# A change to a kernel

A Trainium2 kernel in Tile. Each change is traced through the code before it is run; then its result is given, and at the end why.

## The inputs

From the reference program:

~~~python
D_MODEL = 1024
BATCH = 1
SEQ = 2048
DEPTH = 1
GRID_W = 64
ATTN_HEADS = 8
HEAD_DIM = 64
ATTN_WIDTH = ATTN_HEADS * HEAD_DIM
WIN_ROWS = 8
WIN_COLS = 16
Q_COLS = 16
BAND_COLS = 2 * WIN_COLS
CONV_WIDTH = D_MODEL - ATTN_WIDTH
CONV_K = 31
IN_WIDTH = 3 * ATTN_WIDTH + 2 * CONV_WIDTH
N_EXPERTS = 16
EC_CAPACITY_FACTOR = 2
EXPERT_FF = 2048
NORM_EPS = 1e-6
kernel_name = "hybrid_natten_conformer_ec_moe_encoder"
_drawn_inputs = setup_inputs
def setup_inputs(seed: int = 0) -> dict:
    key = jax.random.key(seed)
    ks = jax.random.split(key, 20)
    f32 = jnp.float32
    nrm = lambda k, shape, scale: jax.random.normal(k, shape, f32) * scale
    gain = lambda k, shape: 1.0 + 0.02 * jax.random.normal(k, shape, f32)
    return {
        "x": jax.random.normal(ks[0], (BATCH, SEQ, D_MODEL), f32),
        "norm1_g": gain(ks[1], (DEPTH, D_MODEL)),
        "w_in": nrm(ks[2], (DEPTH, D_MODEL, IN_WIDTH), D_MODEL ** -0.5),
        "rpb": nrm(ks[3], (DEPTH, ATTN_HEADS, 2 * WIN_ROWS - 1, 2 * WIN_COLS - 1), 0.02),
        "conv_w": nrm(ks[4], (DEPTH, CONV_K, CONV_WIDTH), CONV_K ** -0.5),
        "conv_b": nrm(ks[5], (DEPTH, CONV_WIDTH), 0.02),
        "conv_ln_g": gain(ks[6], (DEPTH, CONV_WIDTH)),
        "conv_ln_b": nrm(ks[7], (DEPTH, CONV_WIDTH), 0.02),
        "attn_out_g": gain(ks[8], (DEPTH, ATTN_WIDTH)),
        "conv_out_g": gain(ks[9], (DEPTH, CONV_WIDTH)),
        "w_out": nrm(ks[10], (DEPTH, D_MODEL, D_MODEL), (2 * DEPTH * D_MODEL) ** -0.5),
        "norm2_g": gain(ks[11], (DEPTH, D_MODEL)),
        "w_router": nrm(ks[12], (DEPTH, D_MODEL, N_EXPERTS), D_MODEL ** -0.5),
        "w_gate": nrm(ks[13], (DEPTH, N_EXPERTS, D_MODEL, EXPERT_FF), D_MODEL ** -0.5),
        "w_up": nrm(ks[14], (DEPTH, N_EXPERTS, D_MODEL, EXPERT_FF), D_MODEL ** -0.5),
        "w_down": nrm(ks[15], (DEPTH, N_EXPERTS, EXPERT_FF, D_MODEL), (2 * DEPTH * EXPERT_FF) ** -0.5),
        "final_g": gain(ks[16], (D_MODEL,)),
    }
def setup_inputs(seed=0):
    import zlib
    import numpy as np
    out = dict(_drawn_inputs(seed))
    spreads = {}
    factors = {'norm1_g': 2.822,
     'rpb': 5.79,
     'conv_b': 3.305,
     'conv_ln_g': 4.918,
     'conv_ln_b': 5.644,
     'attn_out_g': 5.829,
     'conv_out_g': 5.747,
     'norm2_g': 5.831,
     'final_g': 2.859}
    for name, (base, spread) in spreads.items():
        noise = np.random.default_rng([zlib.crc32(name.encode()), seed]).standard_normal(out[name].shape)
        drawn = base * np.exp(spread * noise) if base else spread * noise
        out[name] = __import__('jax').numpy.asarray(drawn.astype(out[name].dtype))
    for name, factor in factors.items():
        out[name] = (out[name] * factor).astype(out[name].dtype)
    return out
~~~

## The kernel

This version passes the check below.

~~~python
from contextlib import ExitStack
import concourse.bass as bass
import concourse.tile as tile
from concourse import bass_utils, mybir
from concourse.masks import make_identity
from concourse._compat import with_exitstack
F32 = mybir.dt.float32
F32R = mybir.dt.float32r
BF16 = mybir.dt.bfloat16
I32 = mybir.dt.int32
AF = mybir.ActivationFunctionType
ALU = mybir.AluOpType
AX = mybir.AxisListType
P = 128
T = 2048
D = 1024
H = 8
E = 16
FF = 2048
CAP = 256
EPS = 1e-6
NEG = -1.0e30
BIG = 1024.0
EULER = 2.718281828459045
N_SLOTS = 22
PT_DVE = 2
POOL_LO = 1
LAG = 12
RG = [(0, 0, 12), (1, 4, 16), (1, 12, 16), (2, 20, 12)]
RV_ROWS = [12, 16, 12]
CB = [(0, 0, 24), (1, 8, 32), (1, 24, 32), (2, 40, 24)]
CV_COLS = [24, 32, 24]
TB_OFF = [0, 1920, 960]
TB_W = 3200
V_AT = [0, 16, 24, 8]
PV_G1, PV_CW, PV_CB, PV_OG = 0, 8, 132, 136
PV_N = 144
C_ONES, C_TRI, C_IOTA, C_BASE, C_AUX = 0, 128, 256, 512, 528
C_N = 528 + 32
@with_exitstack
def kernel_body(
    ctx: ExitStack,
    tc: tile.TileContext,
    x: bass.AP,
    xT: bass.AP,
    w_in: bass.AP,
    tb: bass.AP,
    pv: bass.AP,
    rows: bass.AP,
    w_router: bass.AP,
    w_out: bass.AP,
    w_gate: bass.AP,
    w_up: bass.AP,
    w_down: bass.AP,
    cst: bass.AP,
    out: bass.AP,
    dbg=None,
):
    nc = tc.nc
    dbg = dbg or {}
    ctx.enter_context(tc.manual_schedule())
    const = ctx.enter_context(tc.tile_pool(name="const", bufs=1))
    dram = ctx.enter_context(tc.tile_pool(name="dram", bufs=1, space=bass.MemoryType.DRAM))
    psum = ctx.enter_context(tc.tile_pool(name="psum", bufs=8, space=bass.MemoryType.PSUM))
    tiny = ctx.enter_context(tc.tile_pool(name="tiny", bufs=4))
    sm = ctx.enter_context(tc.tile_pool(name="sm", bufs=8))
    big = ctx.enter_context(tc.tile_pool(name="big", bufs=N_SLOTS))
    counter = [0]
    def uid(s):
        counter[0] += 1
        return f"{s}{counter[0]}"
    def slot(shape, dt=F32):
        return big.tile(shape, dt, tag="s", name=uid("s"))
    def e2(shape, dt=F32):
        return sm.tile(shape, dt, tag="e2", name=uid("e"))
    def col(n=1, dt=F32, tag="c"):
        return tiny.tile([P, n], dt, tag=f"{tag}{n}", name=uid("c"))
    def bank(shape, dt=F32):
        return psum.tile(shape, dt, tag="b", name=uid("b"))
    pe = [None]
    def mm(o, l, r, start, stop):
        pe[0] = nc.tensor.matmul(o, l, r, start=start, stop=stop)
    def tr(o, i, idt):
        pe[0] = nc.tensor.transpose(o, i, idt)
    def load(dst, src):
        i = nc.sync.dma_start(dst, src)
        tc.add_manual_dep(
            i.ins, pe[0].ins.name, mybir.DependencyInfo(mybir.DependencyClass.Sync, mybir.DependencyReason.DATA),
            reason="load order",
        )
    def mm3(o, lh, ll, rh, rl, start, stop):
        mm(o, lh, rh, start, False)
        mm(o, lh, rl, False, False)
        mm(o, ll, rh, False, stop)
    def split(hi, lo, src):
        nc.scalar.activation(hi, src, AF.Copy)
        nc.vector.tensor_tensor(lo, src, hi.bitcast(F32), op=ALU.subtract)
    ident = const.tile([P, P], F32, name="ident")
    make_identity(nc, ident)
    pv_sb = const.tile([P, PV_N], F32, tag="pv", name="pv_sb")
    nc.sync.dma_start(pv_sb, pv)
    ones = const.tile([P, 2], F32, name="ones")
    nc.vector.memset(ones, 1.0)
    nhalf = const.tile([P, 8], F32, name="nhalf")
    nc.gpsimd.memset(nhalf, -0.5)
    euler = const.tile([P, E], F32, name="euler")
    nc.gpsimd.memset(euler, EULER)
    def rsqrt_mean(ss, n, k=1):
        a = col(k)
        nc.vector.tensor_scalar(a, ss, 1.0 / n, EPS, op0=ALU.mult, op1=ALU.add)
        r = col(k)
        nc.gpsimd.tensor_tensor(out=r, in0=a, in1=nhalf[:, :k], op=ALU.pow)
        return r
    qh_scr = dram.tile([H * 64, T], F32R, name="qh_scr")
    ql_scr = dram.tile([H * 64, T], F32R, name="ql_scr")
    kh_scr = dram.tile([H * 64, T], F32R, name="kh_scr")
    kl_scr = dram.tile([H * 64, T], F32R, name="kl_scr")
    v_scr = dram.tile([H, 4, 64, 8, 64], F32, name="v_scr")
    dw_scr = dram.tile([4, P, 4, 512], F32, name="dw_scr")
    y_scr = dram.tile([4, P, 4, 512], F32, name="y_scr")
    acc = dram.tile([T, D], F32, name="acc")
    h2_scr = dram.tile([T, D], F32, name="h2_scr")
    hT = []
    def load_xT(c):
        ts_ = []
        for dh in range(2):
            t = slot([P, 4, 512])
            nc.sync.dma_start(
                t, xT[dh * 512 : (dh + 1) * 512, c * 512 : (c + 1) * 512].rearrange("(a p) t -> p a t", p=P)
            )
            ts_.append(t)
        return ts_
    def load_x(c):
        ts_ = []
        for hf in range(2):
            t = slot([P, 2, D])
            r0 = c * 512 + hf * 256
            nc.sync.dma_start(t, x[r0 : r0 + 256, :].rearrange("(a p) d -> p a d", p=P))
            ts_.append(t)
        return ts_
    def norm_scale(xs):
        ms = col(4, tag="ms")
        for j in range(4):
            t = xs[j // 2][:, j % 2, :]
            nc.scalar.activation(t, t, AF.Square, accum_out=ms[:, j : j + 1])
        return rsqrt_mean(ms, D, 4)
    def spread(r):
        rb = bank([P, 512])
        for j in range(4):
            tr(rb[:, j * P : (j + 1) * P], r[:, j : j + 1].to_broadcast([P, P]), ident)
        return rb
    def norm_apply(c, xt, rb):
        parts = [(slot([P, 4, 512], F32R), slot([P, 4, 512], F32R)) for _ in xt]
        def rest(k):
            dh, bs = k // 2, slice(2 * (k % 2), 2 * (k % 2) + 2)
            hi, lo = parts[dh]
            eng = nc.gpsimd if k == POOL_LO and c else nc.vector
            eng.tensor_tensor(out=lo[:, bs], in0=xt[dh][:, bs], in1=hi[:, bs].bitcast(F32), op=ALU.subtract)
        for k in range(4):
            dh, b = divmod(k, 2)
            v = xt[dh]
            for a in range(2 * b, 2 * b + 2):
                g = pv_sb[:, PV_G1 + dh * 4 + a : PV_G1 + dh * 4 + a + 1]
                nc.vector.scalar_tensor_tensor(v[:, a, :], v[:, a, :], g, rb, op0=ALU.mult, op1=ALU.mult)
            bs = slice(2 * b, 2 * b + 2)
            nc.scalar.activation(parts[dh][0][:, bs], v[:, bs], AF.Copy)
            if k:
                rest(k - 1)
        rest(3)
        hT.append(parts)
    def load_w(*cols):
        raw = const.tile([P, 8, 256], F32, tag="ab", name=uid("raw"))
        n = 256 // len(cols)
        for s, f0 in enumerate(cols):
            nc.sync.dma_start(
                raw[:, :, s * n : (s + 1) * n], w_in[:, f0 : f0 + n].rearrange("(d p) f -> p d f", p=P)
            )
        return raw
    def split_w(raw, s, eng=None):
        w = slot([P, 2, 8, P], F32R)
        v = raw[:, :, s * P : (s + 1) * P]
        nc.scalar.activation(w[:, 0], v, AF.Copy)
        (eng or nc.gpsimd).tensor_tensor(out=w[:, 1], in0=v, in1=w[:, 0].bitcast(F32), op=ALU.subtract)
        return w
    def proj(ps, w, c, permute=False):
        for d in range(8):
            rh, rl = hT[c][d // 4][0][:, d % 4, :], hT[c][d // 4][1][:, d % 4, :]
            if permute:
                rh = rh.rearrange("p (r b c) -> p b r c", r=8, b=4)
                rl = rl.rearrange("p (r b c) -> p b r c", r=8, b=4)
            mm3(ps, w[:, 0, d, :], w[:, 1, d, :], rh, rl, d == 0, d == 7)
    fill, later = [], []
    now, credit = [0], [0.0]
    def pump(t):
        now[0] += t
        credit[0] += t
        while fill and credit[0] >= fill[0][0]:
            cost, f = fill.pop(0)
            credit[0] -= cost
            f()
        if not fill:
            credit[0] = 0.0
        while later and later[0][0] <= now[0]:
            later.pop(0)[1]()
    def conv_block(i, u, parts):
        a = slot([P, T])
        tap_w = lambda k: pv_sb[:, PV_CW + i * 31 + k : PV_CW + i * 31 + k + 1]
        def first(s, e):
            nc.vector.tensor_scalar(
                a[:, s:e], u[:, s:e], tap_w(15), pv_sb[:, PV_CB + i : PV_CB + i + 1], op0=ALU.mult, op1=ALU.add
            )
        def tap(k, s, e):
            sh = k - 15
            s, e = max(s, -sh), min(e, T - max(0, sh))
            nc.vector.scalar_tensor_tensor(
                a[:, s:e], u[:, s + sh : e + sh], tap_w(k), a[:, s:e], op0=ALU.mult, op1=ALU.add
            )
        def to_tokens(b):
            ps = bank([P, 4, P])
            for j in range(4):
                tr(ps[:, j, :], a[:, (b * 4 + j) * P : (b * 4 + j + 1) * P], ident)
            st = e2([P, 4, P])
            nc.scalar.activation(st, ps, AF.Copy)
            nc.scalar.dma_start(dw_scr[b, :, :, i * P : (i + 1) * P], st)
        def finish():
            for b in range(4):
                later.append((now[0] + LAG + 4 * b, lambda b=b: to_tokens(b)))
        def steps(s, e):
            cost = 0.07 + (e - s) / 938
            q = [(cost / 2, lambda: first(s, e))]
            return q + [(cost, lambda k=k: tap(k, s, e)) for k in range(31) if k != 15]
        qs = [steps(s, e) for s, e in parts]
        qs[-1].append((0, finish))
        return qs
    def a_or_g(w, c):
        ps = bank([P, 512])
        proj(ps, w, c)
        return ps
    def gate_a(i, u, wa, wg, c, between=None):
        pg = a_or_g(wg, c)
        sg = e2([P, 512])
        nc.scalar.activation(sg, pg, AF.Sigmoid)
        if between:
            between()
        pa = a_or_g(wa, c)
        nc.vector.tensor_tensor(u[:, c * 512 : (c + 1) * 512], pa, sg, op=ALU.mult)
    def q_part(b, w, c):
        ps = bank([P, 512])
        proj(ps, w, c, permute=True)
        hi, lo = e2([P, 512], F32R), e2([P, 512], F32R)
        nc.scalar.activation(hi, ps, AF.Copy, scale=0.125)
        nc.vector.scalar_tensor_tensor(lo, ps, 0.125, hi.bitcast(F32), op0=ALU.mult, op1=ALU.subtract)
        cs = slice(c * 512, (c + 1) * 512)
        nc.sync.dma_start(qh_scr[b * P : (b + 1) * P, cs].bitcast(F32), hi.bitcast(F32))
        nc.sync.dma_start(ql_scr[b * P : (b + 1) * P, cs].bitcast(F32), lo.bitcast(F32))
    def k_part(b, w, c):
        ps = bank([P, 512])
        proj(ps, w, c)
        hi, lo = e2([P, 512], F32R), e2([P, 512], F32R)
        split(hi, lo, ps)
        cs = slice(c * 512, (c + 1) * 512)
        nc.sync.dma_start(kh_scr[b * P : (b + 1) * P, cs].bitcast(F32), hi.bitcast(F32))
        nc.sync.dma_start(kl_scr[b * P : (b + 1) * P, cs].bitcast(F32), lo.bitcast(F32))
    def v_part(hh, wh, wl, t):
        c, j = divmod(t, 4)
        ps = bank([P, 256])
        for d in range(8):
            lh = hT[c][d // 4][0][:, d % 4, j * P : (j + 1) * P]
            ll = hT[c][d // 4][1][:, d % 4, j * P : (j + 1) * P]
            mm3(ps, lh, ll, wh[:, d, :], wl[:, d, :], d == 0, d == 7)
        st = e2([P, 4, 64])
        nc.scalar.activation(st, ps.rearrange("p (h d) -> p h d", h=4), AF.Copy)
        r0 = 2 * (t % 2)
        nc.scalar.dma_start(
            v_scr[hh * 4 : (hh + 1) * 4, r0 : r0 + 2, :, t // 2, :].rearrange("h r c d -> (r c) h d"), st
        )
    heads = {}
    tbs = {}
    def load_qk(h):
        qt = slot([P, T], F32R)
        hs = slice(h * 64, (h + 1) * 64)
        for scr, o in ((qh_scr, (h % 2) * 64), (ql_scr, (1 - h % 2) * 64)):
            load(qt[o : o + 64].bitcast(F32), scr[hs].bitcast(F32))
        kh = slot([P, T], F32R)
        load(kh.bitcast(F32), kh_scr[hs].bitcast(F32).unsqueeze(0).to_broadcast([2, 64, T]))
        heads[h] = [qt, kh, None, None]
    def load_kl(h):
        if h % 2 == 0:
            kl = slot([P, T], F32R)
            load(kl.bitcast(F32), kl_scr[h * 64 : (h + 2) * 64, :].bitcast(F32))
        else:
            kl = heads[h - 1][2]
        heads[h][2] = kl
    def load_v(h):
        vt = slot([P, 32, 64])
        for cb, (_, c0, ncol) in enumerate(CB):
            load(vt[: 4 * ncol, V_AT[cb] : V_AT[cb] + 8, :], v_scr[h, :, c0 : c0 + ncol])
        heads[h][3] = vt
    def load_tb(h):
        for k, (o, w) in enumerate(((0, TB_OFF[1]), (TB_OFF[1], TB_W - TB_OFF[1]))):
            t = slot([P, w])
            load(t, tb[h, :, o : o + w])
            tbs[h, k] = t
    jobs = [("a", 1), ("q", 2), ("q", 3), ("a", 2), ("k", 0), ("k", 1), ("a", 3), ("k", 2), ("k", 3), ("v", 0), ("v", 1)]
    ws, raws = {}, {}
    def fetch(n):
        kind, i = jobs[n]
        if kind == "a":
            raws[n] = load_w(2048 + i * P, 1536 + i * P)
        elif kind == "v":
            raws[n] = load_w(1024 + i * 256)
        elif i % 2 == 0:
            raws[n] = raws[n + 1] = load_w(512 * (kind == "k") + i * P)
    def prepare(n):
        kind, i = jobs[n]
        raw = raws.pop(n)
        if kind == "v":
            wh, wl = slot([P, 8, 256], F32R), slot([P, 8, 256], F32R)
            nc.scalar.activation(wh, raw, AF.Copy)
            nc.gpsimd.tensor_tensor(out=wl, in0=raw, in1=wh.bitcast(F32), op=ALU.subtract)
            ws[n] = (wh, wl)
        elif kind == "a":
            ws[n] = [split_w(raw, 0), split_w(raw, 1)]
        else:
            ws[n] = [split_w(raw, i % 2)]
    xs, xts = {}, {}
    xs[0] = load_x(0)
    raw = load_w(2048, 1536)
    xts[0] = load_xT(0)
    xs[1], xts[1] = load_x(1), load_xT(1)
    r = norm_scale(xs[0])
    rb = spread(r)
    wg, wa = split_w(raw, 0, nc.vector), split_w(raw, 1, nc.vector)
    norm_apply(0, xts[0], rb)
    raw = load_w(0)
    xs[2], xts[2] = load_x(2), load_xT(2)
    wq = [split_w(raw, s) for s in range(2)]
    u = slot([P, T])
    conv = conv_block(0, u, [(0, 1024 - 15), (1024 - 15, T)])
    for c in range(4):
        if c < 3:
            r = norm_scale(xs[c + 1])
        gate_a(0, u, wa, wg, c)
        if c < 3:
            rb = spread(r)
            norm_apply(c + 1, xts[c + 1], rb)
            if c == 0:
                xs[3], xts[3] = load_x(3), load_xT(3)
        if c == 1 or c == 3:
            fill += conv.pop(0)
        if c == 2:
            fetch(0)
        if c == 3:
            prepare(0)
        for b in range(2):
            q_part(b, wq[b], c)
        pump((0, 0, 8, 16)[c])
    for n, (kind, i) in enumerate(jobs):
        if n + 1 < len(jobs):
            fetch(n + 1)
        w = ws.pop(n)
        if kind == "a":
            u = slot([P, T])
        for c in range(4):
            if c == 2 and n + 1 < len(jobs):
                prepare(n + 1)
            if kind == "a":
                gate_a(i, u, w[1], w[0], c)
                pump(9.4)
            elif kind == "v":
                if i == 1 and c == 3:
                    break
                for t in range(4):
                    v_part(i, *w, c * 4 + t)
                    pump(2.5)
                if i == 1:
                    if c == 0:
                        load_qk(0)
                        load_kl(0)
                    elif c == 1:
                        load_tb(0)
                        load_v(0)
            else:
                (q_part if kind == "q" else k_part)(i, w[0], c)
                pump(4.4)
        if kind == "a":
            fill += conv_block(i, u, [(0, T)])[0]
    attn = [slot([P, 4, 512]) for _ in range(4)]
    ys, ymv, wo = {}, {}, {}
    def conv_load(c):
        ys[c] = slot([P, 4, 512])
        ymv[c] = col(8, tag="mv")
        load(ys[c], dw_scr[c])
    def conv_stats(c, t):
        bst = col(6, tag="bs")
        nc.vector.bn_stats(bst, ys[c][:, t])
        nc.vector.bn_aggr(ymv[c][:, 2 * t : 2 * t + 2], bst)
    def conv_rstd(c):
        ymv[c, "r"] = rsqrt_mean(ymv[c].rearrange("p (r k) -> p r k", k=2)[:, :, 1], 1.0, 4)
    def conv_norm(c, t):
        y = ys[c][:, t]
        nc.vector.tensor_scalar(
            y, y, ymv[c][:, 2 * t : 2 * t + 1], ymv[c, "r"][:, t : t + 1], op0=ALU.subtract, op1=ALU.mult
        )
        nc.gpsimd.tensor_tensor(out=y, in0=y, in1=ln_gb[:, 0], op=ALU.mult)
        nc.gpsimd.tensor_tensor(out=y, in0=y, in1=ln_gb[:, 1], op=ALU.add)
    def conv_store(c):
        nc.gpsimd.dma_start(y_scr[c], ys[c])
    def wo_load(b):
        raw = slot([P, 2, D])
        load(raw, w_out[b * 256 : (b + 1) * 256, :].rearrange("(e p) f -> p e f", p=P))
        wo[b] = [None, None, raw]
    def wo_lead(b, s, k):
        if wo[b][0] is None:
            wo[b][0:2] = slot([P, 2, D], F32R), slot([P, 2, D], F32R)
        hi, lo, raw = (v[:, s, k * 512 : (k + 1) * 512] for v in wo[b])
        nc.scalar.activation(hi, raw, AF.Copy, scale=pv_sb[:, PV_OG + b * 2 + s : PV_OG + b * 2 + s + 1])
    def wo_rest(b, s, k):
        hi, lo, raw = (v[:, s, k * 512 : (k + 1) * 512] for v in wo[b])
        g = pv_sb[:, PV_OG + b * 2 + s : PV_OG + b * 2 + s + 1]
        nc.vector.scalar_tensor_tensor(lo, raw, g, hi.bitcast(F32), op0=ALU.mult, op1=ALU.subtract)
    tiles = [(h, rg, cb) for h in range(H) for rg in range(4) for cb in range(4)]
    st_p, st_pt, sums, outs = {}, {}, {}, {}
    asq, ara = {}, {}
    def scores(i):
        h, rg, cb = tiles[i]
        cv, c0, ncol = CB[cb]
        rv, r0, nr = RG[rg]
        if cb == 0:
            sums[h, rg] = (col(4, tag="nm"), col(4, tag="rs"))
        bt = tbs[h, cv % 2]
        boff = TB_OFF[cv] % TB_OFF[1] + sum(RV_ROWS[:rv]) * ncol
        n = nr * ncol
        qt, kh, kl, vt = heads[h]
        off = (h % 2) * 64
        qs = slice((rg * 4 + cb) * P, (rg * 4 + cb + 1) * P)
        ps = bank([P, 512])
        khv = kh.rearrange("p (r c) -> p r c", c=64)[:, r0 : r0 + nr, c0 : c0 + ncol]
        klv = kl.rearrange("p (r c) -> p r c", c=64)[off : off + 64, r0 : r0 + nr, c0 : c0 + ncol]
        mm(ps[:, :n], qt[:, qs], khv, True, False)
        mm(ps[:, :n], qt[off : off + 64, qs], klv, False, True)
        nm, rs_ = sums[h, rg]
        s = e2([P, 512])
        nc.vector.tensor_tensor_reduce(
            out=s[:, :n], in0=ps[:, :n], in1=bt[:, boff : boff + n], scale=-1.0, scalar=3.0e38,
            op0=ALU.add, op1=ALU.min, accum_out=nm[:, cb : cb + 1],
        )
        nc.scalar.activation(
            s[:, :n], s[:, :n], AF.Exp, bias=nm[:, cb : cb + 1], scale=-1.0, accum_out=rs_[:, cb : cb + 1]
        )
        st_p[i] = s
    def transposes(i):
        h, rg, cb = tiles[i]
        nk = 4 * CB[cb][2]
        nch = RG[rg][2] // 4
        s = st_p.pop(i)
        ps = bank([P, 512])
        for c in range(nch):
            tr(ps[:nk, c * P : (c + 1) * P], s[:, c * nk : (c + 1) * nk], ident)
        pt = e2([P, 512])
        if i % 5 < PT_DVE:
            nc.vector.tensor_copy(pt[:nk, : nch * P], ps[:nk, : nch * P])
        else:
            nc.scalar.activation(pt[:nk, : nch * P], ps[:nk, : nch * P], AF.Copy)
        st_pt[i] = pt
    def values(i):
        h, rg, cb = tiles[i]
        nk = 4 * CB[cb][2]
        rc0, nch = RG[rg][1] // 4, RG[rg][2] // 4
        pt = st_pt.pop(i)
        vt = heads[h][3]
        if cb == 0:
            outs[h, rg] = bank([P, 4, P])
        o = outs[h, rg]
        for c in range(nch):
            at = V_AT[cb] + rc0 + c
            w = 2 if at < 31 else 1
            mm(
                o[:, cb, 0 : w * 64], pt[:nk, c * P : (c + 1) * P], vt[:nk, at : at + w, :],
                c == 0, c == nch - 1,
            )
        if cb == 3:
            ri = col(4, tag="ri")
            nc.vector.reciprocal(ri, sums[h, rg][1])
            nc.vector.tensor_tensor(
                attn[rg][:, :, h * 64 : (h + 1) * 64], o[:, :, 0:64], ri[:, :].unsqueeze(2).to_broadcast([P, 4, 64]), op=ALU.mult
            )
    def attn_sumsq(rg, cb):
        if cb == 0:
            asq[rg] = col(4, tag="as")
        junk = e2([P, 512])
        nc.scalar.activation(junk, attn[rg][:, cb], AF.Square, accum_out=asq[rg][:, cb : cb + 1])
    def attn_rms(rg):
        ara[rg] = rsqrt_mean(asq[rg], 512, 4)
    def attn_scale(rg, cb):
        nc.vector.tensor_scalar(attn[rg][:, cb], attn[rg][:, cb], ara[rg][:, cb : cb + 1], None, op0=ALU.mult)
    gains = const.tile([P, 2 * D], F32, tag="ab", name="gains")
    nc.scalar.dma_start(gains, rows[0:2048].partition_broadcast(P))
    ln_gb, g2 = gains[:, 0:D].rearrange("p (a d) -> p a d", a=2), gains[:, D : 2 * D]
    wr = const.tile([P, 8, E], F32, name="wr")
    nc.scalar.dma_start(wr, w_router.rearrange("p (d e) -> p d e", d=8))
    aff = const.tile([P, 16, E], F32, name="aff")
    ma, mc, ym, yr, xm, hts, r2s, exs = {}, {}, {}, {}, {}, {}, {}, {}
    def stage_x(t):
        xm[t] = slot([P, 2, D])
        nc.sync.dma_start(xm[t][:, 0], x[t * P : (t + 1) * P, :])
    def stage_y(t):
        ym[t] = e2([P, 512])
        nc.sync.dma_start(ym[t], y_scr[t // 4, :, t % 4])
    def stage_z(t):
        nc.scalar.activation(ym[t], ym[t], AF.Silu)
        junk = e2([P, 512])
        ss = col(2, tag="ys")
        nc.scalar.activation(junk, ym[t], AF.Square, accum_out=ss[:, 0:1])
        yr[t] = rsqrt_mean(ss[:, 0:1], 512)
    def stage_w(t):
        nc.vector.tensor_scalar(ym[t], ym[t], yr.pop(t), None, op0=ALU.mult)
    def stage_a(rg, cb):
        if cb == 0:
            ma[rg] = (slot([P, 4, 512], F32R), slot([P, 4, 512], F32R))
        ps = bank([P, 4, P])
        for j in range(4):
            tr(ps[:, j, :], attn[rg][:, cb, j * P : (j + 1) * P], ident)
        hi, lo = (v.rearrange("p j (r k c) -> p j r k c", r=8, k=4)[:, :, :, cb] for v in ma[rg])
        split(hi, lo, ps.rearrange("p j (r c) -> p j r c", r=8))
    def stage_b(t):
        y = ym.pop(t)
        if t % 2 == 0:
            m = slot([P, 2, 2, 4, P], F32R)
            mc[t], mc[t + 1] = m[:, 0], m[:, 1]
        m = mc[t]
        ps = bank([P, 4, P])
        for j in range(4):
            tr(ps[:, j, :], y[:, j * P : (j + 1) * P], ident)
        split(m[:, 0], m[:, 1], ps)
    def stage_c(t, n):
        mh, ml = ma[t // 4]
        ts_, ns = slice((t % 4) * P, (t % 4 + 1) * P), slice(n * 512, (n + 1) * 512)
        ps = bank([P, 512])
        for e in range(8):
            wh, wl = wo[e // 2][0:2]
            lh, ll = (mh[:, e, ts_], ml[:, e, ts_]) if e < 4 else (mc[t][:, 0, e - 4], mc[t][:, 1, e - 4])
            mm3(ps, lh, ll, wh[:, e % 2, ns], wl[:, e % 2, ns], e == 0, e == 7)
        nc.vector.tensor_tensor(xm[t][:, 0, ns], ps, xm[t][:, 0, ns], op=ALU.add)
        if n:
            ss = col(2, tag="ss")
            nc.scalar.activation(xm[t][:, 1], xm[t][:, 0], AF.Square, accum_out=ss[:, 0:1])
            r2s[t] = rsqrt_mean(ss[:, 0:1], D)
    def stage_h(t):
        xt = xm[t]
        nc.sync.dma_start(acc[t * P : (t + 1) * P, :], xt[:, 0])
        nc.vector.scalar_tensor_tensor(xt[:, 1], xt[:, 0], r2s.pop(t), g2, op0=ALU.mult, op1=ALU.mult)
        nc.sync.dma_start(h2_scr[t * P : (t + 1) * P, :], xt[:, 1])
    def stage_d(t):
        xt = xm.pop(t)
        if t % 2 == 0:
            hts[t] = slot([P, 2, 8, P])
            hts[t + 1] = hts[t][:, 1]
            hts[t] = hts[t][:, 0]
        ht = hts[t]
        for b in range(2):
            ps = bank([P, 4, P])
            for j in range(4):
                tr(ps[:, j, :], xt[:, 1, (b * 4 + j) * P : (b * 4 + j + 1) * P], ident)
            if b == 0:
                nc.scalar.activation(ht[:, 0:4], ps, AF.Copy)
            else:
                nc.vector.tensor_copy(ht[:, 4:8], ps)
    def stage_r(t):
        ht = hts.pop(t)
        lg = bank([P, E])
        for d in range(8):
            mm(lg, ht[:, d], wr[:, d, :], d == 0, d == 7)
        mx = col()
        nc.vector.tensor_reduce(mx, lg, axis=AX.X, op=ALU.max)
        ex = col(E, tag="ex")
        nc.vector.tensor_scalar(ex, lg, mx, None, op0=ALU.subtract)
        nc.gpsimd.tensor_tensor(out=ex, in0=euler, in1=ex, op=ALU.pow)
        exs[t] = ex
    def stage_s(t):
        ex = exs.pop(t)
        sx = col()
        nc.vector.tensor_reduce(sx, ex, axis=AX.X, op=ALU.add)
        rx = col()
        nc.vector.reciprocal(rx, sx)
        nc.vector.tensor_scalar(aff[:, t, :], ex, rx, None, op0=ALU.mult)
    row0, rk, wins = [], [], {}
    def stage_k(t):
        if t == 0:
            row0.append(slot([P, 16, P]))
            rk.append(bank([P, 16]))
            mm(rk[0], ones16, zero16, True, False)
        a = aff[:, t, 0:1]
        ps = bank([P, P])
        tr(ps, a.to_broadcast([P, P]), ident)
        row = row0[0][:, t]
        nc.scalar.activation(row, ps, AF.Copy)
        w = []
        for k in range((t + 7) // 8):
            n = min(8, t - 8 * k)
            g = e2([P, 8, P], BF16)
            nc.vector.tensor_scalar(
                g[:, :n], row0[0][:, 8 * k : 8 * k + n], a, None, op0=ALU.is_lt, op1=ALU.add,
                accum_out=cnt[:, t, k : k + 1],
            )
            w += [g[:, j] for j in range(n)]
        eq, g = e2([P, P]), e2([P, P], BF16)
        nc.vector.scalar_tensor_tensor(eq, row, a, tri, op0=ALU.is_equal, op1=ALU.mult)
        nc.vector.scalar_tensor_tensor(g, row, a, eq, op0=ALU.is_lt, op1=ALU.add)
        wins[t] = w + [g]
    def stage_l(t):
        for j, g in enumerate(wins.pop(t)):
            mm(rk[0][:, j : j + 1], g, ones16[:, 0:1], False, j == t == 15)
    NT_ = len(tiles)
    LS, LT = 4, 2
    beside = {}
    def on(i, *fs):
        beside.setdefault(i, []).extend(fs)
    for c in range(4):
        o = 12 * c
        on(o, lambda c=c: conv_load(c))
        for t in range(4):
            on(o + 7 + t, lambda c=c, t=t: conv_stats(c, t))
            on(o + 12 + t, lambda c=c, t=t: conv_norm(c, t))
        on(o + 10, lambda c=c: conv_rstd(c))
        on(o + 16, lambda c=c: conv_store(c))
    for b in range(4):
        on((58, 66, 90, 106)[b], lambda b=b: wo_load(b))
        for n in range(4):
            i = (68, 76, 98, 114)[b] + (2 * n if b < 3 else n)
            on(i, lambda b=b, n=n: wo_lead(b, n // 2, n % 2))
            on(i + 1, lambda b=b, n=n: wo_rest(b, n // 2, n % 2))
    for cb in range(4):
        on(116 + cb, lambda cb=cb: attn_sumsq(0, cb))
        on(120 + cb, lambda cb=cb: attn_scale(0, cb))
        on(121 + cb, lambda cb=cb: attn_sumsq(1, cb))
        on(123 + cb, lambda cb=cb: stage_a(0, cb))
    on(127, lambda: attn_scale(1, 0))
    on(119, lambda: attn_rms(0))
    on(124, lambda: attn_rms(1))
    on(112, lambda: stage_y(0), lambda: stage_y(1))
    on(114, lambda: stage_x(0))
    on(116, lambda: stage_x(1))
    on(120, lambda: stage_y(2))
    on(124, lambda: stage_z(0))
    on(125, lambda: stage_z(1))
    on(126, lambda: stage_w(0))
    on(127, lambda: stage_w(1))
    for i in range(-LS, NT_):
        if i < 0:
            v_part(1, *w, 16 + i)
            pump(100)
        if i + LS < NT_:
            h, rg, cb = tiles[i + LS]
            k = rg * 4 + cb
            if h + 1 < H:
                if k == 1:
                    load_tb(h + 1)
                if k == 3:
                    load_qk(h + 1)
                if k == 5:
                    load_kl(h + 1)
                if k == 7:
                    load_v(h + 1)
            scores(i + LS)
        if 0 <= i + LT < NT_:
            transposes(i + LT)
        if i >= 0:
            values(i)
        for f in beside.pop(i, []):
            f()
    if "attn" in dbg:
        for rg in range(4):
            nc.sync.dma_start(dbg["attn"][rg], attn[rg])
        nc.sync.dma_start(dbg["dw"], dw_scr)
    if "stop2a" in dbg:
        return
    cs_t = e2([P, 512])
    nc.sync.dma_start(cs_t, cst[:, 0:512])
    small = const.tile([P, 2 * PV_N], BF16, tag="pv", name="small")
    nc.vector.tensor_copy(small[:, 0 : 2 * P], cs_t[:, C_ONES : C_ONES + 2 * P])
    ones16, tri = small[:, 0:P], small[:, P : 2 * P]
    levels = const.tile([P, 15], I32, name="levels")
    nc.vector.tensor_copy(levels, cs_t[:, C_IOTA + 1 : C_IOTA + 16])
    zero16 = small[:, 2 * P : 2 * P + 16]
    nc.vector.memset(zero16, 0.0)
    cnt = const.tile([P, 16, 2], F32, name="cnt")
    nc.vector.memset(cnt, 0.0)
    def gate_parts(ts_, e0, g):
        rest = e2([P, 16, g])[:, ts_]
        av = aff[:, ts_, e0 : e0 + g]
        gv = [aux[:, ts_, e0 : e0 + g, 2 + k] for k in range(3)]
        nc.vector.tensor_copy(gv[0], av)
        nc.vector.tensor_tensor(rest, av, gv[0], op=ALU.subtract)
        nc.vector.tensor_copy(gv[1], rest)
        nc.vector.tensor_tensor(gv[2], rest, gv[1], op=ALU.subtract)
    def route(e0, g, bits):
        thr = const.tile([P, g], I32, name=uid("thr"))
        state = {}
        steps = []
        def begin():
            nc.vector.memset(thr, 0)
        def offer(b, nb):
            k = (1 << nb) - 1
            lv = tiny.tile([P, k], I32, tag=f"lv{e0}", name=uid("lv"), bufs=1)
            nc.vector.tensor_scalar(lv, levels[:, :k], b, None, op0=ALU.logical_shift_left)
            cand = tiny.tile([P, k, g], I32, tag=f"cand{e0}", name=uid("cd"), bufs=1)
            nc.vector.tensor_tensor(
                cand, thr[:, :].unsqueeze(1).to_broadcast([P, k, g]), lv[:, :].unsqueeze(2).to_broadcast([P, k, g]),
                op=ALU.bitwise_or,
            )
            ge = e2([P, k, g, 16], BF16)
            nc.vector.tensor_tensor(
                ge, aff[:, :, e0 : e0 + g].rearrange("p t e -> p e t").unsqueeze(1).to_broadcast([P, k, g, 16]),
                cand.bitcast(F32).unsqueeze(3).to_broadcast([P, k, g, 16]), op=ALU.is_ge,
            )
            red = tiny.tile([P, k, g], BF16, tag=f"red{e0}", name=uid("rd"), bufs=2)
            with nc.allow_low_precision("counts up to 16"):
                nc.vector.tensor_reduce(red, ge, axis=AX.X, op=ALU.add)
            state["red"] = red
        def count(b, nb):
            tot = bank([P, (1 << nb) - 1, g])
            mm(tot, ones16, state["red"], True, True)
            state["tot"] = tot
        def take(b, nb):
            k = (1 << nb) - 1
            kf = tiny.tile([P, k, g], F32, tag=f"kf{e0}", name=uid("kf"), bufs=1)
            nc.vector.tensor_scalar(kf, state["tot"], CAP - 0.5, None, op0=ALU.is_ge)
            keep = tiny.tile([P, g], I32, tag=f"kp{e0}", name=uid("kp"), bufs=1)
            with nc.allow_low_precision("counts up to 15"):
                nc.vector.tensor_reduce(keep, kf.rearrange("p k g -> p g k"), axis=AX.X, op=ALU.add)
            nc.vector.scalar_tensor_tensor(thr, keep, b, thr, op0=ALU.logical_shift_left, op1=ALU.bitwise_or)
        b = 30
        prev = None
        while b:
            nb = min(bits, b)
            b -= nb
            def step(b=b, nb=nb, prev=prev):
                if prev is None:
                    begin()
                else:
                    take(*prev)
                offer(b, nb)
            steps.append((step, lambda b=b, nb=nb: count(b, nb)))
            prev = (b, nb)
        av = aff[:, :, e0 : e0 + g]
        def choose():
            take(*prev)
            sel = e2([P, 2, 17, g], BF16)
            state["sel"] = sel
            for k, op in ((0, ALU.is_gt), (1, ALU.is_equal)):
                nc.vector.tensor_tensor(
                    sel[:, k, 0:16], av, thr.bitcast(F32).unsqueeze(1).to_broadcast([P, 16, g]), op=op,
                )
            nc.vector.memset(sel[:, :, 16], 0.0)
        def before():
            sel = state["sel"]
            pre = bank([P, 2, 17, g])
            mm(pre, tri, sel, True, False)
            for t in range(16):
                mm(
                    pre[:, :, t + 1 : 17], ones16, sel[:, :, t].unsqueeze(2).to_broadcast([P, 2, 16 - t, g]),
                    False, t == 15,
                )
            state["pre"] = pre
        def place():
            sel, pre = state["sel"], state["pre"]
            ngt = tiny.tile([P, g], F32, tag=f"ngt{e0}", name=uid("ng"), bufs=1)
            nc.vector.tensor_copy(ngt, pre[:, 0, 16])
            pg, pe_, ke = e2([P, 16, g]), e2([P, 16, g]), e2([P, 16, g])
            nc.vector.scalar_tensor_tensor(pg, pre[:, 0, 0:16], -BIG, sel[:, 0, 0:16], op0=ALU.add, op1=ALU.mult)
            nc.vector.tensor_tensor(pe_, pre[:, 1, 0:16], ngt[:, :].unsqueeze(1).to_broadcast([P, 16, g]), op=ALU.add)
            nc.vector.scalar_tensor_tensor(ke, pe_, float(CAP), sel[:, 1, 0:16], op0=ALU.is_lt, op1=ALU.mult)
            nc.vector.scalar_tensor_tensor(pe_, pe_, -BIG, ke, op0=ALU.add, op1=ALU.mult)
            nc.vector.scalar_tensor_tensor(slots[:, :, e0 : e0 + g], pg, BIG, pe_, op0=ALU.add, op1=ALU.add)
            gate_parts(slice(0, 16), e0, g)
        return steps + [(choose, before), (place, lambda: None)]
    ids, gates, hot = {}, {}, {}
    def one_hot(e, ts_):
        if e not in hot:
            hot[e] = slot([P, 16, 256], BF16)
        for t in ts_:
            nc.vector.tensor_scalar(hot[e][:, t], iota, slots[:, t, e : e + 1], None, op0=ALU.is_equal)
    def make_list(e):
        oh = hot.pop(e)
        lp = bank([P, 2, 8])
        for hf in range(2):
            for t in range(16):
                mm(lp[:, hf, 0:5], oh[:, t, hf * P : (hf + 1) * P], aux[:, t, e, :], t == 0, t == 15)
        ls = col(12, tag="ls")
        l3 = ls.rearrange("p (h k) -> p h k", h=2)
        nc.vector.tensor_copy(l3[:, :, 0:5], lp[:, :, 0:5])
        idx = [col(1, I32, tag="idx") for _ in range(2)]
        for hf in range(2):
            nc.vector.scalar_tensor_tensor(
                idx[hf], l3[:, hf, 0:1], float(P), l3[:, hf, 1:2], op0=ALU.mult, op1=ALU.add
            )
        gt = col(2, tag="gt")
        nc.vector.tensor_tensor(gt, l3[:, :, 3], l3[:, :, 4], op=ALU.add)
        nc.vector.tensor_tensor(gt, gt, l3[:, :, 2], op=ALU.add)
        ids[e], gates[e] = idx, gt
    xs_raw, xsT = {}, {}
    def gather_rows(dst, src, idx):
        for hf in range(2):
            nc.gpsimd.indirect_dma_start(
                out=dst[:, hf, :], out_offset=None, in_=src,
                in_offset=bass.IndirectOffsetOnAxis(ap=idx[hf][:, :1], axis=0),
            )
    def gather(e):
        xs_raw[e] = slot([P, 2, D])
        gather_rows(xs_raw[e], h2_scr[:, :], ids[e])
    def turn(e, b, by_half=False):
        if b == 0:
            xsT[e] = (slot([P, 8, 256], F32R), slot([P, 8, 256], F32R))
        hi, lo = xsT[e]
        ps = bank([P, 2, 256])
        for hf in range(2):
            for j in range(2):
                d = b * 2 + j
                tr(ps[:, j, hf * P : (hf + 1) * P], xs_raw[e][:, hf, d * P : (d + 1) * P], ident)
        split(hi[:, b * 2 : b * 2 + 2], lo[:, b * 2 : b * 2 + 2], ps)
    raw_w, hl_w = {}, {}
    def load_part(u, part):
        e, k = divmod(u, 8)
        fs = slice(k * 256, (k + 1) * 256)
        if part < 2:
            raw = slot([P, 8, 256])
            load(raw, (w_gate, w_up)[part][e][:, fs].rearrange("(d p) f -> p d f", p=P))
        else:
            raw = slot([P, 2, D])
            load(raw, w_down[e][fs, :].rearrange("(c p) m -> p c m", p=P))
        raw_w[u, part] = raw
    def split_part(u, part, k):
        if k == 0:
            shape = [P, 8, 256] if part < 2 else [P, 2, D]
            hl_w[u, part] = (slot(shape, F32R), slot(shape, F32R))
        split(*(v.rearrange("p a b -> p (a b)")[:, k * 1024 : (k + 1) * 1024] for v in (*hl_w[u, part], raw_w[u, part])))
        if k == 1 and 0 < u < NU - 2:
            load_part(u + 2, part)
    hid = {}
    accs = {}
    def up_chunk(e, j):
        u = e * 8 + j // 2
        xh, xl = xsT[e]
        fs = slice((j % 2) * P, (j % 2 + 1) * P)
        ps = bank([P, 2, 256])
        for i in range(2):
            wh, wl = hl_w[u, i]
            for d in range(8):
                mm3(ps[:, i], wh[:, d, fs], wl[:, d, fs], xh[:, d], xl[:, d], d == 0, d == 7)
        return ps
    def act_chunk(e, j, ps):
        s = e2([P, 256])
        nc.scalar.activation(s, ps[:, 0], AF.Silu)
        nc.vector.tensor_tensor(s, s, ps[:, 1], op=ALU.mult)
        h = e2([P, 2, 256], F32R)
        split(h[:, 0], h[:, 1], s)
        hid[e, j] = h
    def down_chunk(e, j):
        if j == 0:
            accs[e] = [bank([P, 512]) for _ in range(4)]
        h = hid.pop((e, j))
        wh, wl = hl_w[e * 8 + j // 2, 2]
        for m in range(2):
            ms = slice(m * P, (m + 1) * P)
            for n in range(2):
                ns = slice(n * 512, (n + 1) * 512)
                mm3(
                    accs[e][m * 2 + n], h[:, 0, ms], h[:, 1, ms], wh[:, j % 2, ns], wl[:, j % 2, ns],
                    j == 0, j == 15,
                )
    def finish_expert(e):
        eo = slot([P, 2, D])
        for m in range(2):
            for n in range(2):
                dst = eo[:, m, n * 512 : (n + 1) * 512]
                g = gates[e][:, m : m + 1]
                if n == 0:
                    nc.scalar.activation(dst, accs[e][m * 2 + n], AF.Copy, scale=g)
                else:
                    nc.vector.tensor_scalar(dst, accs[e][m * 2 + n], g, None, op0=ALU.mult)
            nc.gpsimd.indirect_dma_start(
                out=acc[:, :], out_offset=bass.IndirectOffsetOnAxis(ap=ids[e][m][:, :1], axis=0),
                in_=eo[:, m, :], in_offset=None, compute_op=ALU.add,
            )
    NU = E * 8
    order = [(p_, k) for p_ in range(3) for k in range(2)]
    stage_b(0)
    for t in range(0, 16):
        if t + 2 < 16:
            stage_x(t + 2)
        if t + 3 < 16:
            stage_y(t + 3)
        if t + 1 < 16:
            stage_b(t + 1)
        rg, cb = t // 4 + 1, t % 4
        if rg < 4:
            stage_a(rg, cb)
        if rg + 1 < 4:
            attn_sumsq(rg + 1, cb)
            if cb == 3:
                attn_rms(rg + 1)
        if t >= 1:
            stage_h(t - 1)
        if t + 2 < 16:
            stage_z(t + 2)
        if t >= 2:
            stage_s(t - 2)
        stage_c(t, 0)
        if t + 2 < 16:
            stage_w(t + 2)
        if t < 11:
            attn_scale((t + 5) // 4, (t + 1) % 4)
        if t >= 1:
            stage_d(t - 1)
        if t >= 2:
            stage_k(t - 2)
        stage_c(t, 1)
        if t >= 1:
            stage_r(t - 1)
        if t >= 2:
            stage_l(t - 2)
        if t >= 11:
            load_part(*((0, 0), (0, 1), (0, 2), (1, 0), (1, 1))[t - 11])
    base = e2([P, 48])
    nc.sync.dma_start(base, cst[:, C_BASE : C_BASE + 48])
    load_part(1, 2)
    stage_h(15)
    tables = const.tile([P, 4 * D], BF16, tag="ab", name="tables")
    iota = tables[:, 0:256]
    aux = tables[:, 256 : 256 + 16 * E * 5].rearrange("p (t e k) -> p t e k", t=16, e=E)
    slots = tables[:, 256 + 16 * E * 5 : 256 + 16 * E * 7].bitcast(F32).rearrange("p (t e) -> p t e", e=E)
    stage_s(14)
    stage_d(15)
    nc.vector.tensor_copy(iota, cs_t[:, C_IOTA : C_IOTA + 256])
    nc.vector.tensor_copy(
        aux[:, :, :, 0:2], base[:, 16:48].rearrange("p (t k) -> p t k", k=2).unsqueeze(2).to_broadcast([P, 16, E, 2]),
    )
    stage_k(14)
    gate_parts(slice(0, 15), 0, 1)
    stage_r(15)
    stage_l(14)
    split_part(0, 0, 0)
    split_part(0, 0, 1)
    stage_s(15)
    stage_k(15)
    stage_l(15)
    c0 = col(16, tag="ct")
    nc.vector.tensor_tensor(c0, cnt[:, :, 0], cnt[:, :, 1], op=ALU.add)
    nc.vector.tensor_tensor(c0, base[:, 0:16], c0, op=ALU.subtract)
    nc.vector.tensor_tensor(slots[:, :, 0], c0, rk[0], op=ALU.add)
    one_hot(0, range(16))
    gate_parts(slice(15, 16), 0, 1)
    make_list(0)
    gather(0)
    for p_, k in order[2:]:
        split_part(0, p_, k)
    for b in range(4):
        turn(0, b)
    for part in range(3):
        load_part(2, part)
    todo, early = {}, {}
    def at(j, f, when=todo):
        when.setdefault(j, []).append(f)
    def steps_at(j, steps):
        for k, (f, g) in enumerate(steps):
            at(j + k, f)
            at(j + k + 1, g, early)
    steps_at(0, route(1, 1, 4))
    steps_at(10, route(2, E - 2, 2))
    fin = {}
    def final_load(t):
        y = slot([P, 2, D])
        nc.sync.dma_start(y[:, 0], acc[t * P : (t + 1) * P, :])
        fin[t] = y
    def final_norm(t):
        y = fin[t]
        ss = col(2, tag="ss")
        nc.scalar.activation(y[:, 1], y[:, 0], AF.Square, accum_out=ss[:, 0:1])
        fin[t, "r"] = rsqrt_mean(ss[:, 0:1], D)
    def final_store(t):
        y = fin.pop(t)
        nc.vector.scalar_tensor_tensor(y[:, 1], y[:, 0], fin.pop((t, "r")), last["fg"], op0=ALU.mult, op1=ALU.mult)
        nc.sync.dma_start(out[t * P : (t + 1) * P, :], y[:, 1])
    last = {}
    def last_begin():
        last["fg"] = slot([P, D])
        nc.sync.dma_start(last["fg"], rows[T : T + D].partition_broadcast(P))
        last["mine"] = slot([P, 2, D])
        gather_rows(last["mine"], acc[:, :], ids[E - 1])
    for e in range(1, E):
        j = (e - 1) * 16 + {1: 9, 2: 10}.get(e, 4)
        at(j, lambda e=e: one_hot(e, range(8)))
        at(j + 1, lambda e=e: one_hot(e, range(8, 16)))
        at(j + 2, lambda e=e: make_list(e))
        at(j + 2, lambda e=e: gather(e))
        for b in range(4):
            at(e * 16 - 2 + b // 2, lambda e=e, b=b: turn(e, b))
    at((E - 1) * 16 + 1, last_begin)
    for t in range(16):
        j = (E - 1) * 16 + 2 + t * 3 // 4
        at(j, lambda t=t: final_load(t))
        at(j + 1, lambda t=t: final_norm(t))
        at(j + 2, lambda t=t: final_store(t))
    for jj in range(E * 16 + 1):
        e, j = divmod(jj, 16)
        u = jj // 2
        ps = up_chunk(e, j) if e < E else None
        for f in early.pop(jj, []):
            f()
        if e < E:
            act_chunk(e, j, ps)
        if jj:
            down_chunk(*divmod(jj - 1, 16))
            if j == 0 and e < E:
                finish_expert(e - 1)
        if e == E:
            break
        for f in todo.pop(jj, []):
            f()
        if u + 1 < NU:
            for p_, k in order[(j % 2) * 3 : (j % 2) * 3 + 3]:
                split_part(u + 1, p_, k)
    e = E - 1
    mine, fg = last["mine"], last["fg"]
    res = slot([P, 2, D])
    for m in range(2):
        ss = col(2, tag="fs")
        for n in range(2):
            ns = slice(n * 512, (n + 1) * 512)
            nc.vector.scalar_tensor_tensor(
                mine[:, m, ns], accs[e][m * 2 + n], gates[e][:, m : m + 1], mine[:, m, ns], op0=ALU.mult, op1=ALU.add
            )
        nc.scalar.activation(res[:, m], mine[:, m], AF.Square, accum_out=ss[:, 0:1])
        r = rsqrt_mean(ss[:, 0:1], D)
        nc.vector.scalar_tensor_tensor(res[:, m], mine[:, m], r, fg, op0=ALU.mult, op1=ALU.mult)
        nc.gpsimd.indirect_dma_start(
            out=out, out_offset=bass.IndirectOffsetOnAxis(ap=ids[e][m][:, :1], axis=0),
            in_=res[:, m, :], in_offset=None,
        )
_ARGS = [
    "x", "xT", "w_in", "tb", "pv", "rows", "w_router", "w_out", "w_gate", "w_up", "w_down", "cst",
]
def _bias_index():
    import numpy as np
    none = 15 * 31
    out = np.full((P, TB_W), none, np.int64)
    qr, qc = np.divmod(np.arange(P), 16)
    for cv, ncol in enumerate(CV_COLS):
        cb, c0 = ((0, 0), (1, 8), (3, 40))[cv]
        off = TB_OFF[cv]
        for rv, nr in enumerate(RV_ROWS):
            rg, r0 = ((0, 0), (1, 4), (3, 20))[rv]
            q_r, q_c = (rg * 8 + qr)[:, None, None], (cb * 16 + qc)[:, None, None]
            k_r, k_c = (r0 + np.arange(nr))[None, :, None], (c0 + np.arange(ncol))[None, None, :]
            rs = np.clip(q_r - 4, 0, 24)
            cs = np.clip(q_c - 8, 0, 48)
            ok = (k_r >= rs) & (k_r < rs + 8) & (k_c >= cs) & (k_c < cs + 16)
            at = (k_r - q_r + 7) * 31 + (k_c - q_c + 15)
            out[:, off : off + nr * ncol] = np.where(ok, at, none).reshape(P, -1)
            off += nr * ncol
    return out
def _constants():
    import numpy as np
    p = np.arange(P)
    cst = np.zeros((P, C_N), np.float32)
    cst[:, C_ONES : C_ONES + P] = 1
    cst[:, C_TRI : C_TRI + P] = p[:, None] < p[None, :]
    cst[:, C_IOTA : C_IOTA + 256] = np.arange(256)
    cst[:, C_BASE : C_BASE + 16] = np.arange(16) * P
    for t in range(16):
        cst[:, C_AUX + 2 * t] = t
        cst[:, C_AUX + 2 * t + 1] = p
    return cst
def _layout(inputs):
    import numpy as np
    a = {k: np.asarray(v) for k, v in inputs.items()}
    x = a["x"][0]
    rpb = np.concatenate([a["rpb"][0].reshape(H, -1), np.full((H, 1), NEG, np.float32)], axis=1)
    by_part = lambda v: v.reshape(-1, P).T
    pv = np.concatenate(
        [
            by_part(a["norm1_g"][0]),
            a["conv_w"][0].reshape(31, 4, P).transpose(2, 1, 0).reshape(P, 124),
            by_part(a["conv_b"][0]),
            by_part(a["attn_out_g"][0]),
            by_part(a["conv_out_g"][0]),
        ],
        axis=1,
    )
    res = {
        "x": x,
        "xT": x.T,
        "w_in": a["w_in"][0],
        "tb": rpb[:, _bias_index()],
        "pv": pv,
        "rows": np.concatenate([a["conv_ln_g"][0], a["conv_ln_b"][0], a["norm2_g"][0], a["final_g"]]),
        "w_router": a["w_router"][0].reshape(8, P, E).transpose(1, 0, 2).reshape(P, 8 * E),
        "w_out": a["w_out"][0],
        "w_gate": a["w_gate"][0],
        "w_up": a["w_up"][0],
        "w_down": a["w_down"][0],
        "cst": _constants(),
    }
    return {k: np.ascontiguousarray(v) for k, v in res.items()}
def kernel(**inputs):
    import concourse.bacc as _bacc
    import concourse.tile as _tile
    from concourse import mybir as _mybir
    from concourse.bass_utils import run_bass_kernel_spmd as _run
    nc = _bacc.Bacc("TRN2", target_bir_lowering=False, num_devices=1)
    laid = _layout(inputs)
    arrays, args = {}, []
    for name in _ARGS:
        v = laid[name]
        arrays[f"in_{name}_dram"] = v
        args.append(nc.dram_tensor(f"in_{name}_dram", v.shape, _mybir.dt.from_np(v.dtype), kind="ExternalInput").ap())
    args.append(nc.dram_tensor("out_0_dram", (T, D), _mybir.dt.float32, kind="ExternalOutput").ap())
    with _tile.TileContext(nc) as tc:
        kernel_body(tc, *args)
    r = _run(nc, [arrays], core_ids=[0])
    return r.results[0]["out_0_dram"].reshape(1, T, D)
~~~

## The check

Each version is built for the chip and then run in the instruction-level simulator with its race detector on. The run must end, and the outputs must be finite and agree with the reference within bounds. A version can fail by a data race, a semaphore race, a deadlock, NaN or inf, wrong values, a read of memory that it has not written, or a refusal by the build. The simulator fills memory that was never written with NaN and refuses most reads of bytes that still belong to an earlier tile. Tile gives a tile its slot at its first write; tiles of one tag take their slots in the order in which the code first writes them, while other ready work may be reordered; a deadlock over slots is found when the kernel is built.

## Change 1, to the kernel above

~~~diff
--- before.py
+++ after.py
@@ -202,16 +202,16 @@
             credit[0] = 0.0
         while later and later[0][0] <= now[0]:
             later.pop(0)[1]()
-    def conv_block(i, u, parts):
+    def conv_block(i, u):
         a = slot([P, T])
         tap_w = lambda k: pv_sb[:, PV_CW + i * 31 + k : PV_CW + i * 31 + k + 1]
-        def first(s, e):
+        def first():
             nc.vector.tensor_scalar(
-                a[:, s:e], u[:, s:e], tap_w(15), pv_sb[:, PV_CB + i : PV_CB + i + 1], op0=ALU.mult, op1=ALU.add
-            )
-        def tap(k, s, e):
+                a, u, tap_w(15), pv_sb[:, PV_CB + i : PV_CB + i + 1], op0=ALU.mult, op1=ALU.add
+            )
+        def tap(k):
             sh = k - 15
-            s, e = max(s, -sh), min(e, T - max(0, sh))
+            s, e = max(0, -sh), T - max(0, sh)
             nc.vector.scalar_tensor_tensor(
                 a[:, s:e], u[:, s + sh : e + sh], tap_w(k), a[:, s:e], op0=ALU.mult, op1=ALU.add
             )
@@ -225,13 +225,7 @@
         def finish():
             for b in range(4):
                 later.append((now[0] + LAG + 4 * b, lambda b=b: to_tokens(b)))
-        def steps(s, e):
-            cost = 0.07 + (e - s) / 938
-            q = [(cost / 2, lambda: first(s, e))]
-            return q + [(cost, lambda k=k: tap(k, s, e)) for k in range(31) if k != 15]
-        qs = [steps(s, e) for s, e in parts]
-        qs[-1].append((0, finish))
-        return qs
+        return [(1.3, first)] + [(2.3, lambda k=k: tap(k)) for k in range(31) if k != 15] + [(0, finish)]
     def a_or_g(w, c):
         ps = bank([P, 512])
         proj(ps, w, c)
@@ -301,7 +295,7 @@
             t = slot([P, w])
             load(t, tb[h, :, o : o + w])
             tbs[h, k] = t
-    jobs = [("a", 1), ("q", 2), ("q", 3), ("a", 2), ("k", 0), ("k", 1), ("a", 3), ("k", 2), ("k", 3), ("v", 0), ("v", 1)]
+    jobs = [("q", 1), ("a", 1), ("q", 2), ("q", 3), ("a", 2), ("k", 0), ("k", 1), ("a", 3), ("k", 2), ("k", 3), ("v", 0), ("v", 1)]
     ws, raws = {}, {}
     def fetch(n):
         kind, i = jobs[n]
@@ -327,16 +321,15 @@
     xs[0] = load_x(0)
     raw = load_w(2048, 1536)
     xts[0] = load_xT(0)
-    xs[1], xts[1] = load_x(1), load_xT(1)
     r = norm_scale(xs[0])
     rb = spread(r)
     wg, wa = split_w(raw, 0, nc.vector), split_w(raw, 1, nc.vector)
+    raw = load_w(0)
+    xs[1], xts[1] = load_x(1), load_xT(1)
     norm_apply(0, xts[0], rb)
-    raw = load_w(0)
     xs[2], xts[2] = load_x(2), load_xT(2)
-    wq = [split_w(raw, s) for s in range(2)]
+    wq, raws[0] = split_w(raw, 0), raw
     u = slot([P, T])
-    conv = conv_block(0, u, [(0, 1024 - 15), (1024 - 15, T)])
     for c in range(4):
         if c < 3:
             r = norm_scale(xs[c + 1])
@@ -346,15 +339,10 @@
             norm_apply(c + 1, xts[c + 1], rb)
             if c == 0:
                 xs[3], xts[3] = load_x(3), load_xT(3)
-        if c == 1 or c == 3:
-            fill += conv.pop(0)
-        if c == 2:
-            fetch(0)
         if c == 3:
             prepare(0)
-        for b in range(2):
-            q_part(b, wq[b], c)
-        pump((0, 0, 8, 16)[c])
+        q_part(0, wq, c)
+    fill += conv_block(0, u)
     for n, (kind, i) in enumerate(jobs):
         if n + 1 < len(jobs):
             fetch(n + 1)
@@ -384,7 +372,7 @@
                 (q_part if kind == "q" else k_part)(i, w[0], c)
                 pump(4.4)
         if kind == "a":
-            fill += conv_block(i, u, [(0, T)])[0]
+            fill += conv_block(i, u)
     attn = [slot([P, 4, 512]) for _ in range(4)]
     ys, ymv, wo = {}, {}, {}
     def conv_load(c):
~~~

### Trace

1. The diff, hunk by hunk.
   - `conv_block(i, u)`: the ranges go. `first()` and `tap(k)` cover all of T; the list is now (1.3, first), thirty (2.3, tap), (0, finish). Touches `a` and `u` (pool `big`, tag "s").
   - `jobs`: `("q", 1)` is put in front, giving twelve jobs.
   - Prologue: `load_w(0)` (tag "ab", one buffer) moves ahead of `xs[1]` and `norm_apply(0)`. Only half 0 is split into `wq`; `raws[0]` keeps the raw tile.
   - Loop over c: `fetch(0)`, the conv pieces and `pump` go; `q_part(0, wq, c)` runs alone. `conv_block(0, u)` comes after the loop.
   - Job loop: `fill += conv_block(i, u)`.

2. Tap bounds. `s, e = max(0, -sh), T - max(0, sh)`. For k=0, sh=-15: output 15:2048, input 0:2033. For k=16, sh=1: output 0:2047, input 1:2048. For k=30: output 0:2033, input 15:2048. `first` writes all 2048 columns of `a` before any tap, since it heads the list. Is every column of `u` written first? Block 0 is queued after c=3 of `gate_a(0, u, wa, wg, c)`, blocks 1 to 3 after their c loop. All four 512-column pieces precede the first tap. The lambda binds k, and `a` and `u` are local per call. The edge columns and the tap set are complete.

3. The "ab" buffer. The prologue raw is read by two `split_w` calls, and then `load_w(0)` overwrites it; Tile tracks that reuse. The load sits on the sync queue before `xs[1]`. Can the queue block itself? The splits need the earlier raw load and two free slots, never `xs[1]`. `spread` needs `xs[0]`, already loaded ahead. No cycle.
   Does `raws[0]` survive until `prepare(0)`? No other `load_w` runs in the c loop, because `fetch(0)` is gone. `prepare(0)` at c=3 takes `split_w(raw, 1 % 2)`, columns 128:256, which `load_w(0)` loaded. `fetch(1)` comes after that, at n=0. So the bytes hold.

4. The job indices. Jobs: 0 q1, 1 a1, 2 q2, 3 q3, 4 a2, 5 k0, 6 k1, 7 a3, 8 k2, 9 k3, 10 v0, 11 v1. `fetch(2)` sets raws 2 and 3; `fetch(3)` does nothing, i being odd; `prepare(3)` at n=2, c=2 reads before `fetch(4)` at n=3. The pairs 5/6 and 8/9 run the same way. `q_part(1, w[0], c)` fills rows 128:256 of `qh_scr` and `ql_scr`; rows 0:128 come from the c loop. `wq` is now a tile, and `q_part(0, wq, c)` passes it as one. The final `w` is still job 11's pair for `v_part(1, *w, 16 + i)`.

5. Slots of "s" in the prologue, 22 available. xs0 2, xts0 2, weights 2, xs1 2, xts1 2, parts0 4, xs2 2, xts2 2, wq 1, u 1 make 20 without any release. At c=0, xs0 and xts0 are finished: 16, plus parts1 gives 20; xs1 and xts1 leave, 16; xs3 and xts3 give 20. At c=1, xs2 leaves, 18, parts2 gives 22, xts2 leaves, 20. At c=2, xs3 leaves, 18, parts3 gives 22, then 20. At c=3, q1's weights make 21 even with the a-weights still counted. It fits.

6. Slots in the jobs; could a new tile wait for a release queued behind it? One conv block costs 1.3 + 30·2.3 = 70.3. parts hold 16.
   - n=0: 16 + u0 + a0 + q1 weights = 19; `prepare(1)` makes 21; clock 17.6.
   - n=1: q1 leaves, u1 comes: 21; `prepare(2)` 22; clock 55.2.
   - n=2: 16 + u0 + a0 + u1 + q2 = 20, `prepare(3)` 21. Clock 72.8 passes 70.3, so conv 0 finishes; `first` of block 1 writes a1, at most 22 before u0 leaves. Transposes are set for 84.8 to 96.8.
   - n=3: 16 + a0 + u1 + a1 + q3 = 20, `prepare(4)` 22; clock 90.4.
   - n=4: q3 leaves, u2 makes 22. The first pump reaches 99.8, so a0's last transpose is issued: 21. `prepare(5)` makes 22. Clock 128.

7. The later jobs. Block 1 finishes at 141.2 (140.6 needed), in n=5, whose peak before that is 16 + u1 + a1 + u2 + k0 + k1 = 21. In n=6: 16 + a1 + u2 + a2 + k1 + 2 = 22; clock 163.2. Transposes are due 153.2 to 165.2, so the first pump of n=7, at 172.6, releases a1, and u3 before it made 22. `prepare(8)` then makes 22. Clock 200.8.
   Block 2 (210.9) finishes at 214.0 in n=8. In n=9, `prepare(10)` takes two: 16 + a2 + u3 + a3 + k3 + 2 = 22. Clock 236. Transposes at 226 to 238, the last issued in the pump at 238.5 in n=10; `prepare(11)` then makes 16 + u3 + a3 + 2 + 2 = 22.
   Each 22 waits only on work issued earlier. `fill` never runs dry between blocks: block 1 joins at 55.2, block 2 at 128, block 3 at 200.8, so credit is never reset midway.

8. The handover to attention. Clock at v1 start is 276; block 3 (281.2) finishes at 283.5 inside c=0. Slots are then 16 + a3 + 2 = 19, and `load_qk(0)` plus `load_kl(0)` make 22 even if parts0 were not released. a3's transposes are due 295.5 to 307.5; v1 reaches 306 before the break, and `pump(100)` at i=-4 issues the last. `conv_load(0)` runs at i=0, after every `dw_scr` write in code. Does a read of unwritten `dw_scr` remain? No: all four blocks and four token groups are stored before it.

9. Engines and PSUM. No operand changes kind: `tap` and `first` remain Vector operations on SBUF, and the Trainium skill puts their scalars in the allowed [P, 1] form. The PSUM tag "b" has fewer tiles in flight in the c loop, and `e2` tiles stay local to a part. Values differ only in schedule; each conv sum takes taps in the same order per column.

10. Weighing. No fault stands. The riskiest point is slot pressure, touching exactly 22 in n=3, 4, 6, 7, 9 and 10; it closes because `later[0][0] <= now[0]` issues the old block's transposes in time and each release is earlier in order. The riskiest new access is `prepare(0)` reading `raws[0]`, closed by `wq, raws[0] = split_w(raw, 0), raw` with no `load_w` before `fetch(1)`. The forecast is a pass.

Verdict before the run: it passes the check (chance of passing: 91 in 100).

### Result

The version passed the check.

## Why change 1 passed

A near version deadlocked:

~~~text
DeadlockException: Deadlock detected!
Tile s77_552 (needed by I-567, InstTensorTensor from kernel.py::158) is waiting for a slot of tag 's' of pool 'big' (bufs=22); all of that tag's slots are held by s10_121, s11_124, s17_137, s18_138, s19_139, s20_140, s25_165, s26_168, s27_171, s28_172, s36_240, s37_241, s38_242, s39_243, s43_266, s57_397, s58_398, s59_399, s60_400, s74_549, s75_550, s76_551.
If the tiles on a line above must be live at the same time, raise bufs= for their tag or give some of them another tag.
  line 1119, in kernel: with _tile.TileContext(nc) as tc:
~~~

From that version to this one (the hunks that bear on the fault; 4 others are left out):

~~~diff
--- before.py
+++ after.py
@@ -335,7 +329,6 @@
     norm_apply(0, xts[0], rb)
     xs[2], xts[2] = load_x(2), load_xT(2)
-    wq = [split_w(raw, s) for s in range(2)]
+    wq, raws[0] = split_w(raw, 0), raw
     u = slot([P, T])
-    conv = conv_block(0, u, [(0, 1024 - 15), (1024 - 15, T)])
     for c in range(4):
         if c < 3:
@@ -347,13 +340,8 @@
             if c == 0:
                 xs[3], xts[3] = load_x(3), load_xT(3)
-        if c == 1 or c == 3:
-            fill += conv.pop(0)
-        if c == 2:
-            fetch(0)
         if c == 3:
             prepare(0)
-        for b in range(2):
-            q_part(b, wq[b], c)
-        pump((0, 4, 14, 24)[c])
+        q_part(0, wq, c)
+    fill += conv_block(0, u)
     for n, (kind, i) in enumerate(jobs):
         if n + 1 < len(jobs):
~~~

The place where the near version stops is the prologue's `norm_apply(3, ...)`, run in the trip c=2. The rule, from the check's text and the message: a "s" tile takes one of 22 slots at its first write.

The near message names s77. Counting `uid` calls makes it the last `lo` tile of that `norm_apply`, first written by `eng.tensor_tensor(out=lo[:, bs], ...)`, which reads s43, the second half of `xts[3]`. The 22 holders are wg and wa (s10, s11), the four parts of three chunks (12), both `wq` (s25, s26), `u` (s27), the conv accumulator `a` (s28), s43, and s74 to s76. Only writing s77 lets s43 go, so the build stops and no program exists.

There `fill += conv.pop(0)` at c=1 and `pump((0, 4, 14, 24)[c])` give `first` credit 4 against a cost of about 0.57, so `a` is written before `norm_apply(3, ...)`.

In this version `wq, raws[0] = split_w(raw, 0), raw` holds one weight tile, and `fill += conv_block(0, u)` follows the loop, so `a` comes later. At s77's place the count is 2+1+1+16+1 = 21.

The earlier passing kernel kept both `wq` tiles but pumped 0 at c=1, so `a` was unwritten there: 2+2+1+16+1 = 22.

The trace in hindsight. The forecast was right. Step 5 decided it: it counts one `wq`, `u` and no conv accumulator through `parts3`, at an upper bound of 22 ("parts3 gives 22, then 20"); when the last `lo` tile is first written, the first half of `xts[3]` is already released and 21 are held. It does not say that this tile's own input cannot be released first.

Step 10 is false in "touching exactly 22 in n=3, 4, 6, 7, 9 and 10": n=1 also reaches 22, as 16+u0+a0+2+u1+q2 and as step 6 itself counts.

Step 8 leaves out `load_tb(0)` and `load_v(0)`, three more tiles, which need the release of `parts0`. The pass settles the slot doubts for the build and simulator. A run on a chip: not run.

To carry over. When work that first writes a pool tile is moved earlier or later among other first writes of its tag, recount the slots at each tile whose first write reads an input tile of the same tag, since that input cannot be released before it.
